# A change to a kernel

A Trainium2 kernel in Tile. Each change is traced through the code before it is run; then its result is given, and at the end why.

## The inputs

From the reference program:

~~~python
D_MODEL = 1024
BATCH = 1
SEQ = 256
DEPTH = 2
ATT_HEADS = 8
ATT_HEAD_DIM = 64
ATT_WIDTH = ATT_HEADS * ATT_HEAD_DIM
POOL_GROUPS = 4
POOL_GROUP_DIM = 64
POOL_WIDTH = POOL_GROUPS * POOL_GROUP_DIM
POOL_WINDOWS = (2, 4, 8, 16)
HGRN_HEADS = 4
HGRN_KEY_DIM = 64
HGRN_VAL_DIM = 64
HGRN_WIDTH = HGRN_HEADS * HGRN_KEY_DIM
MIX_WIDTH = ATT_WIDTH + POOL_WIDTH + HGRN_HEADS * HGRN_VAL_DIM
DILATED_GROUPS = ((128, 1), (512, 4), (2048, 16))
NUM_BUCKETS = 32
MAX_DISTANCE = 1024
HGRN_CHUNK = 64
D_FF = 2816
IN_SPLITS = (ATT_WIDTH, ATT_WIDTH, ATT_WIDTH, POOL_WIDTH,
             HGRN_WIDTH, HGRN_HEADS * HGRN_VAL_DIM, HGRN_WIDTH, HGRN_WIDTH,
             HGRN_HEADS * HGRN_VAL_DIM)
IN_COLS = sum(IN_SPLITS)
EPS = 1e-6
NEG = -1e30
kernel_name = "hybrid_dilated_pool_hgrn2_encoder"
_drawn_inputs = setup_inputs
def setup_inputs(seed: int = 0) -> dict:
    key = jax.random.key(seed)
    ks = jax.random.split(key, 20)
    nrm = lambda k, shape, sc: jax.random.normal(k, shape, jnp.float32) * sc
    return {
        "x": nrm(ks[0], (BATCH, SEQ, D_MODEL), 1.0),
        "ffn1_norm": 1.0 + nrm(ks[1], (DEPTH, D_MODEL), 0.1),
        "ffn1_w_gate": nrm(ks[2], (DEPTH, D_MODEL, D_FF), D_MODEL ** -0.5),
        "ffn1_w_up": nrm(ks[3], (DEPTH, D_MODEL, D_FF), D_MODEL ** -0.5),
        "ffn1_w_down": nrm(ks[4], (DEPTH, D_FF, D_MODEL), D_FF ** -0.5),
        "mix_norm": 1.0 + nrm(ks[5], (DEPTH, D_MODEL), 0.1),
        "w_in": nrm(ks[6], (DEPTH, D_MODEL, IN_COLS), D_MODEL ** -0.5),
        "q_norm": 1.0 + nrm(ks[7], (DEPTH, ATT_HEADS, ATT_HEAD_DIM), 0.1),
        "k_norm": 1.0 + nrm(ks[8], (DEPTH, ATT_HEADS, ATT_HEAD_DIM), 0.1),
        "rel_bias": nrm(ks[9], (NUM_BUCKETS, ATT_HEADS), 0.5),
        "pool_w": nrm(ks[10], (DEPTH, POOL_GROUPS, POOL_GROUP_DIM, POOL_GROUP_DIM), POOL_GROUP_DIM ** -0.5),
        "pool_scale": 1.0 + nrm(ks[11], (DEPTH, POOL_WIDTH), 0.1),
        "hgrn_lb_logits": nrm(ks[12], (2, DEPTH, HGRN_WIDTH), 1.0),
        "hgrn_norm": 1.0 + nrm(ks[13], (DEPTH, HGRN_VAL_DIM), 0.1),
        "w_out": nrm(ks[14], (DEPTH, MIX_WIDTH, D_MODEL), MIX_WIDTH ** -0.5),
        "ffn2_norm": 1.0 + nrm(ks[15], (DEPTH, D_MODEL), 0.1),
        "ffn2_w_gate": nrm(ks[16], (DEPTH, D_MODEL, D_FF), D_MODEL ** -0.5),
        "ffn2_w_up": nrm(ks[17], (DEPTH, D_MODEL, D_FF), D_MODEL ** -0.5),
        "ffn2_w_down": nrm(ks[18], (DEPTH, D_FF, D_MODEL), D_FF ** -0.5),
    }
def setup_inputs(seed=0):
    import zlib
    import numpy as np
    out = dict(_drawn_inputs(seed))
    spreads = {}
    factors = {'q_norm': 4.349, 'k_norm': 4.621}
    for name, (base, spread) in spreads.items():
        noise = np.random.default_rng([zlib.crc32(name.encode()), seed]).standard_normal(out[name].shape)
        drawn = base * np.exp(spread * noise) if base else spread * noise
        out[name] = __import__('jax').numpy.asarray(drawn.astype(out[name].dtype))
    for name, factor in factors.items():
        out[name] = (out[name] * factor).astype(out[name].dtype)
    return out
~~~

## The kernel

This version passes the check below. Parts that the changes do not touch are left out, as marked.

~~~python
from contextlib import ExitStack
import numpy as np
import concourse.bass as bass
import concourse.tile as tile
from concourse import mybir
F32 = mybir.dt.float32
F32R = mybir.dt.float32r
U8 = mybir.dt.uint8
AF = mybir.ActivationFunctionType
ALU = mybir.AluOpType
PSUM = bass.MemoryType.PSUM
DRAM = bass.MemoryType.DRAM
P = 128
D = 1024
T = 256
KC = D // P
DFF = 2816
NB = DFF // 256
DEPTH = 2
EPS = 1e-6
NEG = -1e30
LEVELS = (1, 2, 4, 8, 16)
C_GAIN = 0
C_QG = 48
C_KG = 56
C_PS = 64
C_HN = 68
C_LB = 70
C_PW = 78
N_PRM = C_PW + 512
K_ID = 0
K_BO = 128
K_CNT = 256
N_CST = K_CNT + 512
HALF = 1024
IN_NAMES = ("zp", "hq", "q0", "q1", "k1", "k0", "v1", "v0", "hi", "hg")
OUT_NAMES = ("pool", "a0", "a1", "rec")
TOKEN_MAJOR = ("hi", "v0", "v1")
ORDER = (
    (
        "c:0 ga c:1 c:2 gb sums c:3 uv c:4 mm:0 c:5 mm:1 c:6 up:2 nq:0 c:7 mm:2 put:0 up:4 put:1 c:8 nq:1 mm:4 "
        "c:9 up:8 put:2 c:10 mm:8 put:4 up:16 c:11 nk:0 mm:16 put:8 c:12 up:32 c:13 mm:32 put:16 c:14 up:64 c:15 "
        "sc:0 mm:64 sc:1 c:16 put:32 up:128 sc:2 c:17 pool mm:128 put:64 tr:0 tr:1 nk:1 join pv:0 c:18 put:128 c:19 sc:4 sc:5 "
        "tr:2 sc:3 sc:7 rec sc:6 tr:4 tr:3 pv:1 rnorm tr:5 tr:7 tr:6 pv:2 pv:3 o:pool o:a0 o:a1 o:rec "
    ),
    (
        "c:0 ga c:1 gb c:2 c:3 uv sums mm:0 c:4 c:5 mm:1 c:6 up:2 c:7 mm:2 put:0 c:8 nq:0 nq:1 up:4 put:1 c:9 mm:4 put:2 "
        "up:8 c:10 c:11 mm:8 put:4 up:16 c:12 nk:0 mm:16 put:8 c:13 up:32 nk:1 c:14 mm:32 put:16 c:15 up:64 sc:1 mm:64 put:32 sc:0 "
        "sc:2 up:128 c:16 mm:128 put:64 pool c:17 sc:3 tr:1 join tr:0 sc:4 put:128 c:18 rec c:19 sc:7 tr:3 tr:2 pv:0 sc:5 rnorm tr:5 "
        "tr:4 sc:6 pv:1 pv:2 o:pool tr:7 tr:6 pv:3 o:a0 o:a1 o:rec "
    ),
)
LOOK = 4
POOL_HALVES = ((3, 4, 5, 7, 8, 9, 12, 16, 20, 22, 24, 25, 27, 28, 29, 31), (2, 5, 6, 7, 8, 12, 16, 18, 19, 20, 21, 23, 24, 25, 26, 27, 28, 29, 31))
T2 = 10
FFN_HALVES = 6 * NB
IN_HALVES = 24
OUT_HALVES = 8
N_HALVES = DEPTH * (2 * FFN_HALVES + IN_HALVES + OUT_HALVES)
class Trunk:
    def __init__(self, ctx, tc, x_in, xt_in, wall, prm_in, rel_in, cst_in, cst2_in, msk_in, y_out):
# ... lines 62 to 64 left out
        pool = lambda name, bufs=1, **k: ctx.enter_context(tc.tile_pool(name=name, bufs=bufs, **k))
        self.cp = pool("const")
# ... lines 67 to 71 left out
        self.pg = pool("pg", 4, space=PSUM)
        self.py = pool("py", 4, space=PSUM)
# ... lines 74 to 78 left out
        self.x = self.cp.tile([P, 2, D], F32, name="x")
        self.prm = self.cp.tile([P, N_PRM], F32, name="prm")
        self.cst = self.cp.tile([P, N_CST], F32, name="cst")
        self.msk = self.cp.tile([P, 2 * len(LEVELS), 64], U8, name="msk")
        self.ones = self.cp.tile([P, P], F32, name="ones")
        self.bias = self.cp.tile([P, 2, 8, T], F32, name="bias")
        self.lbc = self.cp.tile([P, 3, 4], F32, name="lbc")
        self.qgs = self.cp.tile([P, 8], F32, name="qgs")
        self.xt0 = self.bias[:, 0]
        self.cp.tile([P, 16], F32, name="pad0")
        xr = xt_in.rearrange("p (k t) -> p k t", k=KC)
        nc.scalar.dma_start(self.prm[:, 0:C_PW], prm_in[:, 0:C_PW])
        w0 = self.stage_t[0] = self.stg.tile([P, HALF], F32, tag="stage", name="stage")
# ... lines 92 to 99 left out
        self.ident = self.cst[:, K_ID:K_ID + P]
        nc.scalar.dma_start(self.ident, cst_in[:, K_ID:K_ID + P])
        nc.scalar.dma_start(self.x, x_in.rearrange("p (t d) -> p t d", t=2))
        self.bones = self.cp.tile([P, P], F32R, name="bones")
        cols = self.cp.tile([P, 4], F32, name="cols")
        self.eps, self.one = (cols[:, n:n + 1] for n in range(2))
# ... lines 106 to 109 left out
    def feed_dma(self, upto):
        nc = self.nc
        while self.n_dma <= min(upto, N_HALVES - 1):
            t = self.stg.tile([P, HALF], F32, tag="stage", name="stage")
            nc.sync.dma_start(t, self.wall[self.n_dma])
            self.stage_t[self.n_dma] = t
            self.n_dma += 1
    def feed_split(self, upto):
        while self.n_split <= min(upto, N_HALVES - 1):
            self.split_part(self.n_split, 0, HALF)
            self.n_split += 1
    def split_part(self, i, c0, c1):
        nc = self.nc
        self.feed_dma(i)
        if c0 == 0:
            self.split_t[i] = (self.whl.tile([P, HALF], F32R, tag="hi", name="whi"),
                               self.whl.tile([P, HALF], F32R, tag="lo", name="wlo"))
        (hi, lo), st, s = self.split_t[i], self.stage_t[i], slice(c0, c1)
        nc.scalar.activation(hi[:, s], st[:, s], AF.Copy)
        eng = nc.gpsimd if self.on_pool(i) else nc.vector
        eng.tensor_tensor(lo[:, s], st[:, s], hi[:, s].bitcast(F32), op=ALU.subtract)
    def on_pool(self, i):
        l, n = divmod(i, N_HALVES // DEPTH)
        return n - FFN_HALVES in POOL_HALVES[l]
    def ahead(self, i):
        self.feed_dma(i + LOOK + 4)
        self.feed_split(i + LOOK)
    def mm3(self, out, wh, wl, ah, al, start, stop):
        nc = self.nc
        nc.tensor.matmul(out, lhsT=wh, rhs=ah, start=start, stop=False, skip_group_check=True)
        nc.tensor.matmul(out, lhsT=wh, rhs=al, start=False, stop=False, skip_group_check=True)
        nc.tensor.matmul(out, lhsT=wl, rhs=ah, start=False, stop=stop, skip_group_check=True)
    def mm3t(self, out, ah, al, wh, wl, start, stop):
        nc = self.nc
        nc.tensor.matmul(out, lhsT=ah, rhs=wh, start=start, stop=False, skip_group_check=True)
        nc.tensor.matmul(out, lhsT=ah, rhs=wl, start=False, stop=False, skip_group_check=True)
        nc.tensor.matmul(out, lhsT=al, rhs=wh, start=False, stop=stop, skip_group_check=True)
    def half(self, i, n):
        hi, lo = self.split_t[i]
        v = lambda t: t.rearrange("p (k c) -> p k c", k=n)
        return v(hi), v(lo)
    def gate_up(self, i0, gu):
        for q in range(4):
            self.ahead(i0 + q)
            wh, wl = self.half(i0 + q, 2)
            for tt in range(2):
                s = slice(tt * P, tt * P + P)
                for kk in range(2):
                    k = 2 * q + kk
                    self.mm3t(gu[tt], self.xh[:, k, s], self.xl[:, k, s], wh[:, kk, :], wl[:, kk, :],
                              start=(k == 0), stop=(k == KC - 1))
    def proj_pair(self, i0, accs, mid=None):
        self.ahead(i0)
        ws = [self.half(i0 + n, KC) for n in range(4)]
        order = [(kc, n) for kc in range(4) for n in range(4)] + [(kc, n) for n in range(4) for kc in range(4, KC)]
        for kc, n in order:
            if (kc, n) == (KC - 1, 1) and mid is not None:
                mid()
            wh, wl = ws[n]
            self.mm3(accs[n // 2][:, n % 2, :], wh[:, kc, :], wl[:, kc, :], self.xh[:, kc, :], self.xl[:, kc, :],
                     start=(kc == 0 and n % 2 == 0), stop=(kc == KC - 1 and n % 2 == 1))
    def proj_half(self, i, acc, c):
        self.ahead(i)
        wh, wl = self.half(i, KC)
        for kc in range(KC):
            self.mm3(acc[:, c, :], wh[:, kc, :], wl[:, kc, :], self.xh[:, kc, :], self.xl[:, kc, :],
                     start=(kc == 0 and c == 0), stop=(kc == KC - 1 and c == 1))
    def tok_half(self, i, acc, c):
        self.ahead(i)
        wh, wl = self.half(i, 4)
        for tt in range(2):
            for kk in range(4):
                k = 4 * c + kk
                self.mm3t(acc[:, tt, :], self.xh[:, k, tt * P:tt * P + P], self.xl[:, k, tt * P:tt * P + P],
                          wh[:, kk, :], wl[:, kk, :], start=(k == 0 and tt == 0), stop=(k == KC - 1 and tt == 1))
    def down(self, i, ys, ah, al, first, last, mid=None, post=None):
        for dh in range(2):
            self.ahead(i + dh)
            wh, wl = self.half(i + dh, 2)
            for tt in range(2):
                s = slice(tt * P, tt * P + P)
                for f in range(2):
                    self.mm3t(ys[2 * dh + tt], ah[:, f, s], al[:, f, s], wh[:, f, :], wl[:, f, :],
                              start=(first and f == 0), stop=(last and f == 1))
                if post is not None:
                    post(dh, tt)
            if dh == 0 and mid is not None:
                mid()
    def t2(self, name, dt=F32):
        return self.wk.tile([P, 2, T], dt, tag="t2", name=name, bufs=T2)
    def split(self, src):
        hi, lo = self.t2("hi", F32R), self.t2("lo", F32R)
        self.nc.scalar.activation(hi, src, AF.Copy)
        self.nc.vector.tensor_tensor(lo, src, hi.bitcast(F32), op=ALU.subtract)
        return hi, lo
    def new_xt(self):
        self.xh = self.xp.tile([P, KC, T], F32R, tag="xh", name="xh")
        self.xl = self.xp.tile([P, KC, T], F32R, tag="xl", name="xl")
        self.ss = self.wk.tile([P, 64], F32, tag="ss", name="ss", bufs=2)[:, 0:4]
        self.xps = {}
    def parts(self, stage, k, src):
        nc = self.nc
        g = self.prm[:, C_GAIN + stage * 8 + k:C_GAIN + stage * 8 + k + 1]
        nc.scalar.activation(self.xh[:, k, :], src, AF.Copy, scale=g)
        nc.vector.scalar_tensor_tensor(self.xl[:, k, :], src, g, self.xh[:, k, :].bitcast(F32),
                                       op0=ALU.mult, op1=ALU.subtract)
    def squares(self, stage, dh, tt):
        nc = self.nc
        sq = self.t2("sq").rearrange("p a t -> p (a t)")
        n = 2 * dh + tt
        nc.scalar.activation(sq, self.x[:, tt, dh * 512:dh * 512 + 512], AF.Square, accum_out=self.ss[:, n:n + 1])
        if n == 3 and stage % 3 != 2:
            self.tables = self.tc.keep_in_program_order(
                nc.scalar.preload_act_table_set("natural_log_exp_and_others"))
    def turn(self, stage, dh, tt):
        nc = self.nc
        for j in range(4):
            k = 4 * dh + j
            if tt == 0 and j % 2 == 0:
                self.xps[k // 2] = self.pg.tile([P, 2, T], F32, tag="g", name="xps")
            nc.tensor.transpose(self.xps[k // 2][:, j % 2, tt * P:tt * P + P], self.x[:, tt, k * P:k * P + P], self.ident)
        if tt == 1:
            for k in range(4 * dh, 4 * dh + 4):
                self.parts(stage, k, self.xps[k // 2][:, k % 2, :])
    def rms(self, rows=False):
        nc = self.nc
        rc = self.rc = self.wk.tile([P, 2], F32, tag="rc", name="rc", bufs=2)
# ... lines 237 to 239 left out
        nc.scalar.activation(rc, rc, AF.Exp, scale=-0.5)
        if rows:
            dg = self.wk.tile([P, 2, P], F32, tag="dg", name="dg", bufs=1)
            for tt in range(2):
                nc.vector.tensor_scalar(dg[:, tt, :], self.ident, rc[:, tt:tt + 1], None, op0=ALU.mult)
            ps = self.pg.tile([P, 512], F32, tag="g", name="rps")
            nc.tensor.matmul(ps[:, 0:T], lhsT=self.ones, rhs=dg.rearrange("p a t -> p (a t)"), start=True, stop=True)
            self.r = self.wk.tile([P, T], F32, tag="r", name="r", bufs=1)
            nc.scalar.activation(self.r, ps[:, 0:T], AF.Copy)
    def rb(self):
        return self.r[:, None, :].to_broadcast([P, 2, T])
    def ffn(self, stage, post):
        nc = self.nc
        i0 = self.cur
# ... lines 254 to 260 left out
        hs = {}
        ys = None
        for b in range(NB):
            if b == min(4, NB - 1) and stage == 0:
                self.setup(silu)
            gu = [self.pg.tile([P, 512], F32, tag="g", name="gu") for _ in range(2)]
# ... lines 267 to 275 left out
            def turn(h=h, b=b):
                hp = self.pg.tile([P, 2, T], F32, tag="g", name="hp")
                for f in range(2):
                    for tt in range(2):
                        nc.tensor.transpose(hp[:, f, tt * P:tt * P + P], h[:, tt, f * P:f * P + P], self.ident)
                hs[b] = self.split(hp)
            if b == 0:
                ys = [self.py.tile([P, 512], F32, tag="y", name="ya") for _ in range(4)]
# ... lines 284 to 291 left out
    def xt_hook(self, stage):
        return self.new_xt if stage < 5 else (lambda: None)
    def add(self, y, by, dh, tt, post):
        s = self.x[:, tt, dh * 512:dh * 512 + 512]
        self.nc.vector.scalar_tensor_tensor(s, y, by, s, op0=ALU.mult, op1=ALU.add)
        post(dh, tt)
    def to_stage(self, stage):
        def post(dh, tt):
            self.squares(stage, dh, tt)
            self.turn(stage, dh, tt)
        return post
    def out_part(self, dh, tt):
        yr = self.y_out.rearrange("p (t d) -> p t d", t=2)
        s = slice(dh * 512, dh * 512 + 512)
        self.nc.sync.dma_start(yr[:, tt, s], self.x[:, tt, s])
    def setup(self, after):
        nc = self.nc
        cst2 = self.mx.tile([32, 1024], F32, tag="dw", name="cst2", bufs=2)
        rel = self.mx.tile([32, 8], F32, tag="rel", name="rel")
        mskf = self.mx.tile([P, 2 * len(LEVELS), 64], F32, tag="Kp", name="mskf", bufs=2)
# ... lines 312 to 319 left out
        ps = self.pg.tile([P, 512], F32, tag="g", name="bps")
        nc.tensor.matmul(ps[0:8, :], lhsT=rel, rhs=cst2[:, 0:512], start=True, stop=True)
        brow = self.mx.tile([8, 512], F32, tag="dw", name="brow", bufs=2)
        nc.vector.tensor_tensor(brow, ps[0:8, :], cst2[0:8, 512:1024], op=ALU.add)
        dr = self.dr.tile([8, 512], F32, name="drow")
        nc.gpsimd.dma_start(dr, brow)
        skew = self.dr.tile([P, 8, 512], F32, name="skew")
        a, b = dr[:, :], skew[:, :, :]
        nc.gpsimd.dma_start(skew, bass.AP(tensor=a.tensor, offset=a.offset, ap=[[0, P], [512, 8], [1, 512]]))
        for qt in range(2):
            src = bass.AP(tensor=b.tensor, offset=b.offset + 255 - 128 * qt, ap=[[8 * 512 - 1, P], [512, 8], [1, 256]])
            nc.gpsimd.dma_start(self.bias[:, qt], src)
        nc.vector.tensor_scalar(self.qgs, self.prm[:, C_QG:C_QG + 8], 0.125, None, op0=ALU.mult)
    def lower_bounds(self):
        nc = self.nc
        l0 = self.prm[:, C_LB:C_LB + 4]
        l1 = self.prm[:, C_LB + 4:C_LB + 8]
        tl = lambda n: self.mx.tile([P, 4], F32, tag="lb" + n, name="lb" + n)
        m, e0, e1, s, lb, z = (tl(n) for n in ("m", "e0", "e1", "s", "lb", "z"))
        nc.vector.tensor_tensor(m, l0, l1, op=ALU.max)
        nc.vector.tensor_tensor(e0, l0, m, op=ALU.subtract)
        nc.vector.tensor_tensor(e1, l1, m, op=ALU.subtract)
        with self.tc.issue_after(self.tables.ins):
            nc.scalar.activation(e0, e0, AF.Exp)
            nc.scalar.activation(e1, e1, AF.Exp)
        nc.vector.tensor_tensor(s, e0, e1, op=ALU.add)
        nc.vector.reciprocal(s, s)
        nc.vector.tensor_tensor(e0, e0, s, op=ALU.mult)
        nc.vector.tensor_tensor(e1, e1, s, op=ALU.mult)
        nc.vector.tensor_tensor(lb, e0, e1, op=ALU.add)
        nc.vector.tensor_tensor(lb, lb, e0, op=ALU.subtract)
        nc.vector.tensor_scalar(e1, lb, -1.0, 1.0, op0=ALU.mult, op1=ALU.add)
        nc.vector.tensor_copy(self.lbc[:, 0, :], lb)
        nc.vector.tensor_copy(self.lbc[:, 2, :], e1)
        nc.vector.tensor_scalar(z, e1, 0.0, NEG, op0=ALU.is_le, op1=ALU.mult)
        nc.vector.tensor_scalar(e1, e1, 2.0 ** -40, None, op0=ALU.max)
        nc.scalar.activation(e1, e1, AF.Ln)
        nc.vector.tensor_tensor(self.lbc[:, 1, :], e1, z, op=ALU.add)
    def mixer(self, l):
        nc = self.nc
        mx, pg, py = self.mx, self.pg, self.py
        i0 = self.cur
        o0 = i0 + IN_HALVES
        V = {}
        def tl(tag, shape, dt=F32, **k):
            return mx.tile(shape, dt, tag=tag, name=tag, **k)
        def bank(name):
            return pg.tile([P, 2, T], F32, tag="g", name=name)
        def gates_evac(ga, gb):
            fl = V["fl"] = tl("dw", [P, 4, T], bufs=2)
            nc.vector.tensor_tensor(fl[:, 0:2, :], ga, self.rb(), op=ALU.mult)
            nc.vector.tensor_tensor(fl[:, 2:4, :], gb, self.rb(), op=ALU.mult)
        def gates_a():
            fl = V["fl"]
            ta = V["ta"] = tl("dw", [P, 4, T], bufs=2)
            nc.scalar.activation(ta, fl, AF.Abs)
            nc.scalar.activation(ta, ta, AF.Exp, scale=-1.0)
            nc.scalar.activation(ta, ta, AF.Ln, bias=self.one)
            nc.vector.scalar_tensor_tensor(ta, fl, 0.0, ta, op0=ALU.min, op1=ALU.subtract)
        def gates_b():
# ... lines 380 to 391 left out
            V["tot", 1] = f.rearrange("p h t -> p (h t)")
        def hq_evac(acc):
            q = V["q"] = tl("q", [P, 4, T])
            r = self.r[0:64, None, 0:T].to_broadcast([64, 2, T])
            r2 = self.r[64:128, None, 0:T].to_broadcast([64, 2, T])
            nc.vector.tensor_tensor(q[0:64, 0:4:2, :], acc[0:64], r, op=ALU.mult)
            nc.vector.tensor_tensor(q[64:128, 1:4:2, :], acc[64:128], r2, op=ALU.mult)
            nc.scalar.activation(q[64:128, 0:4:2, :], q[0:64, 0:4:2, :], AF.Copy)
            nc.scalar.activation(q[0:64, 1:4:2, :], q[64:128, 1:4:2, :], AF.Copy)
        def lev_init():
            q, k, f = V["q"], V["k"], V["tot", 1].rearrange("p (h t) -> p h t", h=4)
            U = V["U"] = tl("U", [P, 4, T])
            W = V["W"] = tl("W", [P, 4, T])
            a, b = slice(0, 64), slice(64, 128)
            nc.scalar.activation(W[a], k[a], AF.Copy)
            nc.scalar.activation(U[b], k[b], AF.Copy)
            nc.vector.tensor_tensor(U[a], q[a], f[a], op=ALU.mult)
            nc.vector.tensor_tensor(W[b], q[b], f[b], op=ALU.mult)
            V["tots"] = tl("dw", [P, 4 * T], bufs=2)
        def lev_up(m):
            n = 2 * T // m
            o = 4 * T - 4 * n
            old = V["tot", m // 2].rearrange("p (n c) -> p n c", c=2)
            for nm, c in (("U", 1), ("W", 0)):
                t = V[nm].rearrange("p h t -> p (h t)").rearrange("p (n c) -> p n c", c=m)[:, :, c * m // 2:(c + 1) * m // 2]
                nc.vector.tensor_tensor(t, t, old[:, :, 1 - c:2 - c].to_broadcast([P, 4 * T // m, m // 2]), op=ALU.mult)
            if m < 128:
                new = V["tot", m] = V["tots"][:, o:o + 2 * n]
                nc.vector.tensor_tensor(new[:, :, None], old[:, :, 0:1], old[:, :, 1:2], op=ALU.mult)
        def lev_mm(m):
            if m == 0:
                ps = V["ps", m] = [py.tile([P, 512], F32, tag="y", name="lev")]
            else:
                ps = V["ps", m] = [py.tile([P, 512], F32, tag="y", name="lev") for _ in range(2)]
                U, W = V["U"], V["W"]
                dirs = ((slice(0, 64), W, U), (slice(64, 128), U, W))
            for hb in range(8):
# ... lines 429 to 438 left out
                for d in range(2):
# ... lines 440 to 444 left out
                    elif b == 0:
                        s, t = (slice(e * P, e * P + P) for e in (d, 1 - d))
                        nc.tensor.matmul(ps[d][:, h * P:h * P + P], lhsT=K[p, h, s], rhs=Q[p, h, t],
                                         start=(h == 0), stop=(h == 3), skip_group_check=True)
        def lev_put(m):
            ps = V["ps", m]
            f = lambda t: t.rearrange("p a b -> p (a b)")
# ... lines 452 to 469 left out
            else:
                V["Ao"] = tl("Kp", [P, 8, P], bufs=2)
                for d in range(2):
                    nc.scalar.activation(f(V["Ao"][:, 4 * d:4 * d + 4]), ps[d], AF.Copy)
        def lev_join():
            for e in range(2):
                p = slice(e * 64, e * 64 + 64)
                nc.vector.tensor_copy(V["Ad"][p, :, p], V["A"][p])
        def rec_mm():
            ops = V["ops"] = bank("ops")
            vh = V["vh"]
            for hp in range(2):
                for e in range(2):
                    h = 2 * hp + e
                    for tb in range(2):
                        for n, sb in enumerate((tb, 1 - tb)):
                            A = V["Ad"][:, 2 * h + tb, :] if sb == tb else V["Ao"][:, 4 * sb + h, :]
# ... lines 487 to 490 left out
        def head_rs(sq, tag):
            ps = pg.tile([P, 512], F32, tag="g", name="hss")
            f = lambda t: t.rearrange("p a t -> p (a t)")
            hi, lo = self.split(sq)
            nc.tensor.matmul(ps, lhsT=self.bones, rhs=f(hi), start=True, stop=False)
            nc.tensor.matmul(ps, lhsT=self.bones, rhs=f(lo), start=False, stop=True)
            rs = self.t2(tag)
            rf = rs.rearrange("p a t -> p (a t)")
            nc.scalar.activation(rf, ps, AF.Ln, scale=1.0 / 64, bias=self.eps)
            nc.scalar.activation(rf, rf, AF.Exp, scale=-0.5)
            return rs
        def rec_norm():
            ops = V["ops"]
            sq = self.t2("sq")
            nc.scalar.activation(sq, ops, AF.Square)
            rs = head_rs(sq, "rrs")
            nc.vector.tensor_tensor(rs, rs, ops, op=ALU.mult)
            nc.vector.scalar_tensor_tensor(rs, rs, self.prm[:, C_HN + l:C_HN + l + 1], V["hg"],
                                           op0=ALU.mult, op1=ALU.mult)
            V["yrec"] = self.split(rs)
        def hg_evac(acc):
            hg = V["hg"] = tl("hg", [P, 2, T])
            t = self.t2("hgt")
            nc.vector.tensor_tensor(hg, acc, self.rb(), op=ALU.mult)
            nc.scalar.activation(t, hg, AF.Abs)
            nc.scalar.activation(t, t, AF.Exp, scale=-1.0)
            nc.scalar.activation(t, t, AF.Ln, bias=self.one)
            nc.vector.scalar_tensor_tensor(t, hg, 0.0, t, op0=ALU.min, op1=ALU.subtract)
            nc.scalar.activation(t, t, AF.Exp)
            nc.vector.tensor_tensor(hg, hg, t, op=ALU.mult)
        def qk_evac(which, j, acc):
            z = V["z" + which, j] = self.t2("z" + which)
            nc.vector.tensor_tensor(z, acc, self.rb(), op=ALU.mult)
            sq = V["sq" + which, j] = self.t2("sq")
            nc.scalar.activation(sq, z, AF.Square)
        def qk_norm(which, j):
            z = V["z" + which, j]
            rs = head_rs(V["sq" + which, j], "qrs")
            for n in range(2):
                c = 4 * l + 2 * j + n
                g = self.qgs[:, c:c + 1] if which == "q" else self.prm[:, C_KG + c:C_KG + c + 1]
                nc.vector.scalar_tensor_tensor(z[:, n, :], z[:, n, :], g, rs[:, n, :], op0=ALU.mult, op1=ALU.mult)
            if j == 0:
                V["H" + which] = tl("H" + which, [P, 8, T], F32R)
                if which == "q":
                    V["Lq"] = tl("Lq", [P, 4, T], F32R)
            H = V["H" + which]
            halves = (slice(0, 64), slice(64, 128))
            for e in range(2):
                a, b = halves[e], halves[1 - e]
                hh = H[:, 4 * j + e:4 * j + e + 3:2, :]
                nc.scalar.activation(hh[a], z[a], AF.Copy)
                if which == "q":
                    nc.vector.tensor_copy(hh[b], z[a])
                    nc.vector.tensor_tensor(V["Lq"][a, 2 * j:2 * j + 2, :], z[a], hh[a].bitcast(F32), op=ALU.subtract)
                else:
                    nc.vector.tensor_tensor(hh[b], z[a], hh[a].bitcast(F32), op=ALU.subtract)
        def tok_evac(dst, col, acc):
            for tt in range(2):
                nc.scalar.activation(dst[:, tt, col:col + T], acc[:, tt, :], AF.Copy,
                                     scale=self.rc[:, tt:tt + 1])
        def att_scores(h):
            j, e = divmod(h, 2)
            p = slice(e * 64, e * 64 + 64)
            sc = bank("sc")
            for qt in range(2):
                s = slice(qt * P, qt * P + P)
                nc.tensor.matmul(sc[:, qt, :], lhsT=V["Hq"][:, h, s], rhs=V["Hk"][:, h, :],
                                 start=(qt == 0), stop=False, skip_group_check=True)
                nc.tensor.matmul(sc[:, qt, :], lhsT=V["Lq"][p, j, s], rhs=V["Hk"][p, h, :],
                                 start=False, stop=(qt == 1), skip_group_check=True)
            pt = V["P", h] = self.t2("P")
            st = V["st", h] = tl("st", [P, 8], bufs=3)
            for qt in range(2):
                nc.vector.tensor_tensor_reduce(pt[:, qt, :], sc[:, qt, :], self.bias[:, qt, h, :], scale=1.0,
                                               scalar=-3.0e38, op0=ALU.add, op1=ALU.max, accum_out=st[:, qt:qt + 1])
            nc.vector.tensor_scalar(st[:, 2:4], st[:, 0:2], -1.0, None, op0=ALU.mult)
            for qt in range(2):
                nc.scalar.activation(pt[:, qt, :], pt[:, qt, :], AF.Exp, bias=st[:, 2 + qt:3 + qt],
                                     accum_out=st[:, 4 + qt:5 + qt])
            nc.vector.reciprocal(st[:, 6:8], st[:, 4:6])
            for qt in range(2):
                nc.vector.tensor_scalar(pt[:, qt, :], pt[:, qt, :], st[:, 6 + qt:7 + qt], None, op0=ALU.mult)
        def att_tr(h):
            pt = V["P", h]
            tp = bank("tp")
            for kt in range(2):
                for qt in range(2):
                    nc.tensor.transpose(tp[:, kt, qt * P:qt * P + P], pt[:, qt, kt * P:kt * P + P], self.ident)
            pT = V["PT", h] = self.t2("PT")
            nc.scalar.activation(pT, tp, AF.Copy)
        def att_pv(hp):
            va = V["va"]
            if hp % 2 == 0:
# ... lines 585 to 592 left out
            if hp % 2 == 1:
                V["yatt", hp // 2] = self.split(pv)
        def zp_evac(acc):
            u = V["u"] = tl("u", [P, 2, T + 32])
            nc.gpsimd.memset(u[:, :, 0:16], 0.0)
            nc.gpsimd.memset(u[:, :, T + 16:T + 32], 0.0)
            nc.vector.tensor_tensor(u[:, :, 16:16 + T], acc, self.rb(), op=ALU.mult)
        def pool_sums():
            u = V["u"]
            s2 = tl("Kp", [P, 2, T + 32], bufs=2)
# ... lines 603 to 614 left out
            nc.gpsimd.tensor_tensor(pm, pm, u[:, :, 16:16 + T], op=ALU.subtract)
        def pool_out():
            ps = bank("pps")
            for n in range(2):
                c = C_PW + (2 * l + n) * P
                nc.tensor.matmul(ps[:, n, :], lhsT=self.prm[:, c:c + P], rhs=V["pm"][:, n, :], start=(n == 0),
                                 stop=(n == 1), skip_group_check=True)
            yh, yl = V["ypool"] = self.t2("yh", F32R), self.t2("yl", F32R)
            for n in range(2):
                sc = self.prm[:, C_PS + 2 * l + n:C_PS + 2 * l + n + 1]
                nc.scalar.activation(yh[:, n, :], ps[:, n, :], AF.Copy, scale=sc)
                nc.vector.scalar_tensor_tensor(yl[:, n, :], ps[:, n, :], sc, yh[:, n, :].bitcast(F32),
                                               op0=ALU.mult, op1=ALU.subtract)
        ga, gb = bank("ga"), bank("gb")
        self.proj_pair(i0, (ga, gb), mid=lambda: self.rms(rows=True))
# ... lines 630 to 634 left out
        ev = {
            "hq": hq_evac, "zp": zp_evac, "hg": hg_evac,
            "q0": lambda a: qk_evac("q", 0, a), "q1": lambda a: qk_evac("q", 1, a),
            "k0": lambda a: qk_evac("k", 0, a), "k1": lambda a: qk_evac("k", 1, a),
            "hi": lambda a: tok_evac(V["vh"], 0, a),
            "v0": lambda a: tok_evac(V["va"], 0, a), "v1": lambda a: tok_evac(V["va"], T, a),
        }
        acc = {}
        def take(n):
            nm, c = IN_NAMES[n // 2], n % 2
            if c == 0:
                acc[nm] = bank(nm)
            (self.tok_half if nm in TOKEN_MAJOR else self.proj_half)(i0 + 4 + n, acc[nm], c)
            if c == 1:
                ev[nm](acc[nm])
        ys = []
        def out(nm):
            n = OUT_NAMES.index(nm)
            if n == 0:
                ys.extend(py.tile([P, 512], F32, tag="y", name="wo") for _ in range(4))
            src = V["yatt", int(nm[1])] if nm[0] == "a" else V["y" + nm]
            last = n == len(OUT_NAMES) - 1
            if last:
                self.new_xt()
            post = lambda dh, tt: self.add(ys[2 * dh + tt], 1.0, dh, tt, self.to_stage(3 * l + 2))
            self.down(o0 + 2 * n, ys, *src, first=n == 0, last=last, post=post if last else None)
        do = {
            "c": take, "ga": gates_a, "gb": gates_b, "uv": lev_init, "up": lev_up, "mm": lev_mm,
            "put": lev_put, "join": lev_join, "sums": pool_sums, "pool": pool_out, "nq": lambda j: qk_norm("q", j),
            "nk": lambda j: qk_norm("k", j), "sc": att_scores, "tr": att_tr, "pv": att_pv, "rec": rec_mm,
            "rnorm": rec_norm, "o": out,
        }
        for step in ORDER[l].split():
# ... lines 668 to 687 left out
def trunk_kernel(tc, *aps):
    with ExitStack() as ctx:
        ctx.enter_context(tc.manual_schedule(engines={mybir.EngineType.SP}))
        Trunk(ctx, tc, *aps).body()
def _cols(w):
    n = w.shape[1] // P
    return w.reshape(KC, P, n, P).transpose(2, 1, 0, 3).reshape(n, P, HALF)
def _toks(w):
    n = w.shape[1] // 256
    return w.reshape(2, 4, P, n, 256).transpose(3, 0, 2, 1, 4).reshape(2 * n, P, HALF)
def _pairs(g, u):
    v = lambda w: w.reshape(4, 2, P, NB, 256).transpose(3, 0, 2, 1, 4)
    return np.concatenate([v(g), v(u)], axis=-1).reshape(4 * NB, P, HALF)
def _rows(w):
    n = w.shape[0] // 256
    return w.reshape(n, 2, P, 2, 512).transpose(0, 3, 2, 1, 4).reshape(2 * n, P, HALF)
def _in_order():
    a = np.arange
    part = lambda o: a(o, o + 256)
    ff, fb = part(2304), part(2560)
    gates = np.concatenate([np.concatenate([ff[64 * h:64 * h + 64], fb[64 * h:64 * h + 64]]) for h in range(4)])
    cols = dict(q0=part(0), q1=part(256), k0=part(512), k1=part(768), v0=part(1024), v1=part(1280), zp=part(1536),
                hq=part(1792), hi=part(2048), hg=part(2816))
    return [("gates", gates)] + [(n, cols[n]) for n in IN_NAMES]
def _out_order():
    a = np.arange
    rows = dict(a0=a(0, 256), a1=a(256, 512), pool=a(512, 768), rec=a(768, 1024))
    return np.concatenate([rows[n] for n in OUT_NAMES])
def _pack(inp):
    wall = np.empty((N_HALVES, P, HALF), np.float32)
    n = 0
    def put(a):
        nonlocal n
        wall[n:n + len(a)] = a
        n += len(a)
    for l in range(DEPTH):
        for part in ("ffn1", "mix", "ffn2"):
            if part == "mix":
                for nm, cols in _in_order():
                    put((_toks if nm in TOKEN_MAJOR else _cols)(inp["w_in"][l][:, cols]))
                put(_rows(inp["w_out"][l][_out_order()]))
                continue
            gu = _pairs(inp[part + "_w_gate"][l], inp[part + "_w_up"][l])
# ... lines 731 to 736 left out
    prm = np.zeros((P, N_PRM), np.float32)
    for l in range(DEPTH):
        for s, nm in enumerate(("ffn1_norm", "mix_norm", "ffn2_norm")):
            c = C_GAIN + (3 * l + s) * 8
            prm[:, c:c + 8] = inp[nm][l].reshape(8, P).T
        prm[:, C_QG + 4 * l:C_QG + 4 * l + 4] = inp["q_norm"][l].reshape(4, P).T
        prm[:, C_KG + 4 * l:C_KG + 4 * l + 4] = inp["k_norm"][l].reshape(4, P).T
        prm[:, C_PS + 2 * l:C_PS + 2 * l + 2] = inp["pool_scale"][l].reshape(2, P).T
        prm[0:64, C_HN + l] = inp["hgrn_norm"][l]
        prm[64:128, C_HN + l] = inp["hgrn_norm"][l]
# ... lines 747 to 771 left out
    cst2 = np.zeros((32, 1024), np.float32)
    cst2[buck, np.arange(511)] = 1.0
# ... lines 774 to 778 left out
def kernel(**inputs):
    import concourse.bacc as bacc
    from concourse.bass_utils import run_bass_kernel_spmd
    inp = {k: np.asarray(v) for k, v in inputs.items()}
    x, xt, wall, prm = _pack(inp)
    cst, cst2, msk = _constants()
    arrays = dict(x=x, x_t=xt, w_all=wall, params=prm, rel=np.ascontiguousarray(inp["rel_bias"]), cst=cst, cst2=cst2, msk=msk)
    nc = bacc.Bacc("TRN2", target_bir_lowering=False, num_devices=1)
    args = [nc.dram_tensor(n, a.shape, mybir.dt.from_np(a.dtype), kind="ExternalInput").ap() for n, a in arrays.items()]
    args.append(nc.dram_tensor("y_t", (P, 2 * D), F32, kind="ExternalOutput").ap())
# ... lines 789 to 794 left out
~~~

## The check

Each version is built for the chip and then run in the instruction-level simulator with its race detector on. The run must end, and the outputs must be finite and agree with the reference within bounds. A version can fail by a data race, a semaphore race, a deadlock, NaN or inf, wrong values, a read of memory that it has not written, or a refusal by the build. The simulator fills memory that was never written with NaN and refuses most reads of bytes that still belong to an earlier tile. Tile gives a tile its slot at its first write; tiles of one tag take their slots in the order in which the code first writes them, while other ready work may be reordered; a deadlock over slots is found when the kernel is built.

## Change 1, to the kernel above

~~~diff
--- before.py
+++ after.py
@@ -33,21 +33,22 @@
 K_CNT = 256
 N_CST = K_CNT + 512
 HALF = 1024
-IN_NAMES = ("zp", "hq", "q0", "q1", "k1", "k0", "v1", "v0", "hi", "hg")
-OUT_NAMES = ("pool", "a0", "a1", "rec")
-TOKEN_MAJOR = ("hi", "v0", "v1")
+IN_NAMES = ("zp", "hq", "q", "k", "hi", "hg", "v")
+OUT_NAMES = ("pool", "rec", "a0", "a1")
+WIDE = ("q", "k", "v")
+IN_STEPS = [(nm, c) for nm in IN_NAMES for c in range(4 if nm in WIDE else 2)]
 ORDER = (
     (
-        "c:0 ga c:1 c:2 gb sums c:3 uv c:4 mm:0 c:5 mm:1 c:6 up:2 nq:0 c:7 mm:2 put:0 up:4 put:1 c:8 nq:1 mm:4 "
-        "c:9 up:8 put:2 c:10 mm:8 put:4 up:16 c:11 nk:0 mm:16 put:8 c:12 up:32 c:13 mm:32 put:16 c:14 up:64 c:15 "
-        "sc:0 mm:64 sc:1 c:16 put:32 up:128 sc:2 c:17 pool mm:128 put:64 tr:0 tr:1 nk:1 join pv:0 c:18 put:128 c:19 sc:4 sc:5 "
-        "tr:2 sc:3 sc:7 rec sc:6 tr:4 tr:3 pv:1 rnorm tr:5 tr:7 tr:6 pv:2 pv:3 o:pool o:a0 o:a1 o:rec "
+        "c:0 ga c:1 c:2 gb sums c:3 uv c:4 mm:0 c:5 mm:1 put:0 up:2 c:6 mm:2 put:1 c:7 up:4 ns:q mm:4 put:2 c:8 up:8 nq:0 "
+        "c:9 nq:1 mm:8 put:4 up:16 c:10 mm:16 put:8 c:11 ns:k up:32 c:12 nk:0 mm:32 put:16 sc:0 c:13 nk:1 up:64 "
+        "sc:1 c:14 mm:64 put:32 up:128 sc:2 c:15 mm:128 put:64 join tr:0 tr:1 put:128 sc:3 c:16 tr:2 tr:3 rec pool c:17 "
+        "rnorm tr:4 tr:5 c:18 tr:6 tr:7 o:pool c:19 pv:0 pv:1 pv:2 o:rec pv:3 o:a0 o:a1 "
     ),
     (
-        "c:0 ga c:1 gb c:2 c:3 uv sums mm:0 c:4 c:5 mm:1 c:6 up:2 c:7 mm:2 put:0 c:8 nq:0 nq:1 up:4 put:1 c:9 mm:4 put:2 "
-        "up:8 c:10 c:11 mm:8 put:4 up:16 c:12 nk:0 mm:16 put:8 c:13 up:32 nk:1 c:14 mm:32 put:16 c:15 up:64 sc:1 mm:64 put:32 sc:0 "
-        "sc:2 up:128 c:16 mm:128 put:64 pool c:17 sc:3 tr:1 join tr:0 sc:4 put:128 c:18 rec c:19 sc:7 tr:3 tr:2 pv:0 sc:5 rnorm tr:5 "
-        "tr:4 sc:6 pv:1 pv:2 o:pool tr:7 tr:6 pv:3 o:a0 o:a1 o:rec "
+        "c:0 ga c:1 c:2 gb sums c:3 uv c:4 mm:0 c:5 mm:1 put:0 up:2 c:6 mm:2 put:1 c:7 up:4 ns:q mm:4 put:2 c:8 up:8 nq:0 "
+        "c:9 nq:1 mm:8 put:4 up:16 c:10 mm:16 put:8 c:11 ns:k up:32 c:12 nk:0 mm:32 put:16 sc:0 c:13 nk:1 up:64 "
+        "sc:1 c:14 mm:64 put:32 up:128 sc:2 c:15 mm:128 put:64 join tr:0 tr:1 put:128 sc:3 c:16 tr:2 tr:3 rec pool c:17 "
+        "rnorm tr:4 tr:5 c:18 tr:6 tr:7 o:pool c:19 pv:0 pv:1 pv:2 o:rec pv:3 o:a0 o:a1 "
     ),
 )
 LOOK = 4
@@ -182,6 +183,15 @@
                 k = 4 * c + kk
                 self.mm3t(acc[:, tt, :], self.xh[:, k, tt * P:tt * P + P], self.xl[:, k, tt * P:tt * P + P],
                           wh[:, kk, :], wl[:, kk, :], start=(k == 0 and tt == 0), stop=(k == KC - 1 and tt == 1))
+    def wide_half(self, i, accs, c):
+        self.ahead(i)
+        wh, wl = self.half(i, 2)
+        for tt in range(2):
+            s = slice(tt * P, tt * P + P)
+            for kk in range(2):
+                k = 2 * c + kk
+                self.mm3t(accs[tt], self.xh[:, k, s], self.xl[:, k, s], wh[:, kk, :], wl[:, kk, :],
+                          start=(k == 0), stop=(k == KC - 1))
     def down(self, i, ys, ah, al, first, last, mid=None, post=None):
         for dh in range(2):
             self.ahead(i + dh)
@@ -320,7 +330,7 @@
         ps = self.pg.tile([P, 512], F32, tag="g", name="bps")
         nc.tensor.matmul(ps[0:8, :], lhsT=rel, rhs=cst2[:, 0:512], start=True, stop=True)
         brow = self.mx.tile([8, 512], F32, tag="dw", name="brow", bufs=2)
-        nc.vector.tensor_tensor(brow, ps[0:8, :], cst2[0:8, 512:1024], op=ALU.add)
+        nc.vector.scalar_tensor_tensor(brow, ps[0:8, :], -1.0, cst2[0:8, 512:1024], op0=ALU.mult, op1=ALU.subtract)
         dr = self.dr.tile([8, 512], F32, name="drow")
         nc.gpsimd.dma_start(dr, brow)
         skew = self.dr.tile([P, 8, 512], F32, name="skew")
@@ -329,7 +339,8 @@
         for qt in range(2):
             src = bass.AP(tensor=b.tensor, offset=b.offset + 255 - 128 * qt, ap=[[8 * 512 - 1, P], [512, 8], [1, 256]])
             nc.gpsimd.dma_start(self.bias[:, qt], src)
-        nc.vector.tensor_scalar(self.qgs, self.prm[:, C_QG:C_QG + 8], 0.125, None, op0=ALU.mult)
+        nc.vector.scalar_tensor_tensor(self.qgs, self.prm[:, C_QG:C_QG + 8], -0.125, self.prm[:, C_KG:C_KG + 8],
+                                       op0=ALU.mult, op1=ALU.mult)
     def lower_bounds(self):
         nc = self.nc
         l0 = self.prm[:, C_LB:C_LB + 4]
@@ -518,55 +529,60 @@
             nc.vector.scalar_tensor_tensor(t, hg, 0.0, t, op0=ALU.min, op1=ALU.subtract)
             nc.scalar.activation(t, t, AF.Exp)
             nc.vector.tensor_tensor(hg, hg, t, op=ALU.mult)
-        def qk_evac(which, j, acc):
-            z = V["z" + which, j] = self.t2("z" + which)
-            nc.vector.tensor_tensor(z, acc, self.rb(), op=ALU.mult)
-            sq = V["sq" + which, j] = self.t2("sq")
-            nc.scalar.activation(sq, z, AF.Square)
-        def qk_norm(which, j):
-            z = V["z" + which, j]
-            rs = head_rs(V["sq" + which, j], "qrs")
+        def qk_evac(which, accs):
+            ss = V["ss" + which] = tl("hs", [P, 2, 8], bufs=2)
+            for tt in range(2):
+                z = V["z" + which, tt] = self.t2("z" + which).rearrange("p a t -> p (a t)")
+                nc.scalar.activation(z, accs[tt], AF.Copy, scale=self.rc[:, tt:tt + 1])
+                sq = self.t2("sq").rearrange("p a t -> p (a t)")
+                nc.scalar.activation(sq, z, AF.Square)
+                nc.vector.tensor_reduce(ss[:, tt, :], sq.rearrange("p (h c) -> p h c", c=64), axis=mybir.AxisListType.X, op=ALU.add)
+            nc.scalar.activation(ss, ss, AF.Ln, scale=1.0 / 64, bias=self.eps)
+            nc.scalar.activation(ss, ss, AF.Exp, scale=-0.5)
+        def qk_scale(which):
+            for tt in range(2):
+                z = V["z" + which, tt].rearrange("p (h c) -> p h c", c=64)
+                nc.vector.tensor_tensor(z, z, V["ss" + which][:, tt, :, None].to_broadcast([P, 8, 64]), op=ALU.mult)
+        def qk_turn(which, j):
+            H, L = (V[nm + which] if j else V.setdefault(nm + which, tl(nm + which, [P, 4, T], F32R)) for nm in "HL")
+            tp = bank("tp")
             for n in range(2):
-                c = 4 * l + 2 * j + n
-                g = self.qgs[:, c:c + 1] if which == "q" else self.prm[:, C_KG + c:C_KG + c + 1]
-                nc.vector.scalar_tensor_tensor(z[:, n, :], z[:, n, :], g, rs[:, n, :], op0=ALU.mult, op1=ALU.mult)
-            if j == 0:
-                V["H" + which] = tl("H" + which, [P, 8, T], F32R)
-                if which == "q":
-                    V["Lq"] = tl("Lq", [P, 4, T], F32R)
-            H = V["H" + which]
-            halves = (slice(0, 64), slice(64, 128))
-            for e in range(2):
-                a, b = halves[e], halves[1 - e]
-                hh = H[:, 4 * j + e:4 * j + e + 3:2, :]
-                nc.scalar.activation(hh[a], z[a], AF.Copy)
-                if which == "q":
-                    nc.vector.tensor_copy(hh[b], z[a])
-                    nc.vector.tensor_tensor(V["Lq"][a, 2 * j:2 * j + 2, :], z[a], hh[a].bitcast(F32), op=ALU.subtract)
-                else:
-                    nc.vector.tensor_tensor(hh[b], z[a], hh[a].bitcast(F32), op=ALU.subtract)
-        def tok_evac(dst, col, acc):
+                for tt in range(2):
+                    c = (2 * j + n) * P
+                    nc.tensor.transpose(tp[:, n, tt * P:tt * P + P], V["z" + which, tt][:, c:c + P], self.ident)
+            s = slice(2 * j, 2 * j + 2)
+            if which == "k":
+                nc.scalar.activation(H[:, s, :], tp, AF.Copy)
+                nc.vector.tensor_tensor(L[:, s, :], tp, H[:, s, :].bitcast(F32), op=ALU.subtract)
+                return
+            for n in range(2):
+                i = 2 * j + n
+                g = self.qgs[:, 4 * l + i:4 * l + i + 1]
+                nc.scalar.activation(H[:, i, :], tp[:, n, :], AF.Copy, scale=g)
+                nc.vector.scalar_tensor_tensor(L[:, i, :], tp[:, n, :], g, H[:, i, :].bitcast(F32),
+                                               op0=ALU.mult, op1=ALU.subtract)
+        def tok_evac(dst, accs):
             for tt in range(2):
-                nc.scalar.activation(dst[:, tt, col:col + T], acc[:, tt, :], AF.Copy,
-                                     scale=self.rc[:, tt:tt + 1])
-        def att_scores(h):
-            j, e = divmod(h, 2)
-            p = slice(e * 64, e * 64 + 64)
-            sc = bank("sc")
+                nc.scalar.activation(dst[:, tt, :], accs[tt], AF.Copy, scale=self.rc[:, tt:tt + 1])
+        def att_scores(hp):
+            sc = [bank("sc") for _ in range(2)]
             for qt in range(2):
                 s = slice(qt * P, qt * P + P)
-                nc.tensor.matmul(sc[:, qt, :], lhsT=V["Hq"][:, h, s], rhs=V["Hk"][:, h, :],
-                                 start=(qt == 0), stop=False, skip_group_check=True)
-                nc.tensor.matmul(sc[:, qt, :], lhsT=V["Lq"][p, j, s], rhs=V["Hk"][p, h, :],
-                                 start=False, stop=(qt == 1), skip_group_check=True)
+                for n, (a, b) in enumerate(("HH", "HL", "LH")):
+                    for e in range(2):
+                        p = slice(e * 64, e * 64 + 64)
+                        nc.tensor.matmul(sc[e][:, qt, :], lhsT=V[a + "q"][p, hp, s], rhs=V[b + "k"][p, hp, :],
+                                         start=(qt == 0 and n == 0), stop=(qt == 1 and n == 2), skip_group_check=True)
+            for e in range(2):
+                softmax(2 * hp + e, sc[e])
+        def softmax(h, sc):
             pt = V["P", h] = self.t2("P")
-            st = V["st", h] = tl("st", [P, 8], bufs=3)
+            st = tl("st", [P, 8], bufs=3)
             for qt in range(2):
                 nc.vector.tensor_tensor_reduce(pt[:, qt, :], sc[:, qt, :], self.bias[:, qt, h, :], scale=1.0,
-                                               scalar=-3.0e38, op0=ALU.add, op1=ALU.max, accum_out=st[:, qt:qt + 1])
-            nc.vector.tensor_scalar(st[:, 2:4], st[:, 0:2], -1.0, None, op0=ALU.mult)
+                                               scalar=3.0e38, op0=ALU.add, op1=ALU.min, accum_out=st[:, qt:qt + 1])
             for qt in range(2):
-                nc.scalar.activation(pt[:, qt, :], pt[:, qt, :], AF.Exp, bias=st[:, 2 + qt:3 + qt],
+                nc.scalar.activation(pt[:, qt, :], pt[:, qt, :], AF.Exp, scale=-1.0, bias=st[:, qt:qt + 1],
                                      accum_out=st[:, 4 + qt:5 + qt])
             nc.vector.reciprocal(st[:, 6:8], st[:, 4:6])
             for qt in range(2):
@@ -634,18 +650,17 @@
         V["vh"] = tl("vh", [P, 2, T])
         ev = {
             "hq": hq_evac, "zp": zp_evac, "hg": hg_evac,
-            "q0": lambda a: qk_evac("q", 0, a), "q1": lambda a: qk_evac("q", 1, a),
-            "k0": lambda a: qk_evac("k", 0, a), "k1": lambda a: qk_evac("k", 1, a),
-            "hi": lambda a: tok_evac(V["vh"], 0, a),
-            "v0": lambda a: tok_evac(V["va"], 0, a), "v1": lambda a: tok_evac(V["va"], T, a),
+            "q": lambda a: qk_evac("q", a), "k": lambda a: qk_evac("k", a), "v": lambda a: tok_evac(V["va"], a),
+            "hi": lambda a: tok_evac(V["vh"], (a[:, 0, :], a[:, 1, :])),
         }
         acc = {}
         def take(n):
-            nm, c = IN_NAMES[n // 2], n % 2
+            nm, c = IN_STEPS[n]
+            wide = nm in WIDE
             if c == 0:
-                acc[nm] = bank(nm)
-            (self.tok_half if nm in TOKEN_MAJOR else self.proj_half)(i0 + 4 + n, acc[nm], c)
-            if c == 1:
+                acc[nm] = [pg.tile([P, 512], F32, tag="g", name=nm) for _ in range(2)] if wide else bank(nm)
+            (self.wide_half if wide else self.tok_half if nm == "hi" else self.proj_half)(i0 + 4 + n, acc[nm], c)
+            if c == (3 if wide else 1):
                 ev[nm](acc[nm])
         ys = []
         def out(nm):
@@ -660,8 +675,8 @@
             self.down(o0 + 2 * n, ys, *src, first=n == 0, last=last, post=post if last else None)
         do = {
             "c": take, "ga": gates_a, "gb": gates_b, "uv": lev_init, "up": lev_up, "mm": lev_mm,
-            "put": lev_put, "join": lev_join, "sums": pool_sums, "pool": pool_out, "nq": lambda j: qk_norm("q", j),
-            "nk": lambda j: qk_norm("k", j), "sc": att_scores, "tr": att_tr, "pv": att_pv, "rec": rec_mm,
+            "put": lev_put, "join": lev_join, "sums": pool_sums, "pool": pool_out, "ns": qk_scale, "nq": lambda j: qk_turn("q", j),
+            "nk": lambda j: qk_turn("k", j), "sc": att_scores, "tr": att_tr, "pv": att_pv, "rec": rec_mm,
             "rnorm": rec_norm, "o": out,
         }
         for step in ORDER[l].split():
@@ -695,6 +710,8 @@
 def _toks(w):
     n = w.shape[1] // 256
     return w.reshape(2, 4, P, n, 256).transpose(3, 0, 2, 1, 4).reshape(2 * n, P, HALF)
+def _wides(w):
+    return w.reshape(4, 2, P, 512).transpose(0, 2, 1, 3).reshape(4, P, HALF)
 def _pairs(g, u):
     v = lambda w: w.reshape(4, 2, P, NB, 256).transpose(3, 0, 2, 1, 4)
     return np.concatenate([v(g), v(u)], axis=-1).reshape(4 * NB, P, HALF)
@@ -706,8 +723,7 @@
     part = lambda o: a(o, o + 256)
     ff, fb = part(2304), part(2560)
     gates = np.concatenate([np.concatenate([ff[64 * h:64 * h + 64], fb[64 * h:64 * h + 64]]) for h in range(4)])
-    cols = dict(q0=part(0), q1=part(256), k0=part(512), k1=part(768), v0=part(1024), v1=part(1280), zp=part(1536),
-                hq=part(1792), hi=part(2048), hg=part(2816))
+    cols = dict(q=a(0, 512), k=a(512, 1024), v=a(1024, 1536), zp=part(1536), hq=part(1792), hi=part(2048), hg=part(2816))
     return [("gates", gates)] + [(n, cols[n]) for n in IN_NAMES]
 def _out_order():
     a = np.arange
@@ -724,7 +740,7 @@
         for part in ("ffn1", "mix", "ffn2"):
             if part == "mix":
                 for nm, cols in _in_order():
-                    put((_toks if nm in TOKEN_MAJOR else _cols)(inp["w_in"][l][:, cols]))
+                    put((_wides if nm in WIDE else _toks if nm == "hi" else _cols)(inp["w_in"][l][:, cols]))
                 put(_rows(inp["w_out"][l][_out_order()]))
                 continue
             gu = _pairs(inp[part + "_w_gate"][l], inp[part + "_w_up"][l])
~~~

### Trace

1. The hunks, in the diff's order.
- Constants and `ORDER`: `IN_NAMES` has seven names, `WIDE` and `IN_STEPS` are new, `OUT_NAMES` moves `rec` to second, and both layers get one new step order.
- `wide_half`: matmuls into two banks of tag `g`, N=512, four weight halves.
- `setup`: `brow` is negated; `qgs` becomes -0.125 times q gain times k gain.
- `qk_evac`, `qk_scale`, `qk_turn`: z is token-major in two `t2` tiles, with new tag `hs`; tags `Hq`, `Lq`, `Hk`, `Lk` are [P,4,T]; transposes go through a `g` bank.
- `tok_evac`, `att_scores`, `softmax`: a head pair per call, two `g` banks, two `t2` tiles; min replaces max.
- `ev`, `take`, `do`: dispatch. `_wides`, `_in_order`, `_pack`: host layout.

2. Do the step numbers match the halves? `IN_STEPS` gives zp 0-1, hq 2-3, q 4-7, k 8-11, hi 12-13, hg 14-15, v 16-19. That is 20 halves, plus 4 for the gates, so `IN_HALVES = 24` holds. `_wides` reshapes rows as (4,2,P,512), so half c holds k = 2c+kk with 512 columns. `wide_half` reads `self.half(i, 2)` with `k = 2 * c + kk`: c=0 gives k 0,1; c=2 gives 4,5; c=3 gives 6,7, and `stop=(k == KC - 1)` falls on the last. Each accumulator is one full 2 KiB bank with its own start. The layout closes. `_out_order` follows `OUT_NAMES`, and `ORDER` ends `o:rec pv:3 o:a0 o:a1`, so index 3 is last as `out` expects.

3. Is the sign consistent? `brow` is -1·ps - cst2 = -(ps + cst2). `qgs` carries -0.125, so the scores are negated too. The reduce with `op1=ALU.min` gives minus the true maximum, and `AF.Exp, scale=-1.0, bias=st[:, qt:qt + 1]` gives exp(true - max). The k gain may be folded into q, because both gains are per column of the same head and `prm` stores them with the same `reshape(4, P).T`. For i = 2j+n, `4 * l + i` is the right column. k itself needs no gain. The values close.

4. Are the new operands legal? `wide_half` streams 512 columns into one bank. `scalar_tensor_tensor` on `brow` has one PSUM input and one from SBUF, within the Trainium skill's PSUM limit of one PSUM tensor input per VectorE instruction; so do the `L` writes in `qk_turn`. In `att_scores` the two e values use different row halves of the array, but write `sc[0]` and `sc[1]`, separate tiles and banks, so two row tiles never write one bank. `H` and `L` shrink from 20 T-rows to 16, and `hs` adds 128 bytes, so space does not grow.

5. Does each read have its writer? sc:0 and sc:1 read `Hk` rows 0 and 1, both written by nk:0. sc:2 follows nk:1. nq:0 and nq:1 precede both. tr:0 to tr:7 follow the `P` tiles of sc:0 to sc:3. pv:0 follows c:19, where `va` is filled. `V["st", h]` is no longer stored; `att_pv` is partly left out, and no printed line reads it. The parsing of `ns:q` in `mixer` is left out.

6. Do the four `g` banks suffice? During c:4 to c:7 q holds two. During c:8 to c:11 k holds two, and nq:0 and nq:1 pass through the others. During c:16 to c:19 v holds two; `rec` takes a third (`ops`), `pool` takes the fourth and gives it back after its evacuation. `rnorm` then takes the fourth as `hss`. The count fits, provided `hss` can be written and read.

7. Do the ten `t2` slots suffice? The tag is unchanged at `T2 = 10`. Live tiles in code order:
- After c:7: zq0, zq1; freed by nq:1. After c:11: zk0, zk1; freed by nk:1.
- sc:0, sc:1, sc:2: P0 to P5, six live. c:15's `hgt` is temporary.
- tr:0, tr:1: PT0 and PT1 replace P0 and P1, six live.
- sc:3: P6, P7, eight live.
- tr:2, tr:3: PT2 and PT3 replace P2 and P3, still eight.
- `pool`: `yh` and `yl`, ten live.
Whether `pm` in the partly hidden `pool_sums` uses this tag is not shown; it is dead after pool's matmuls, so the ten stand without it.

8. What does `rnorm` need next? `sq = self.t2("sq")`, then `head_rs` calls `self.split(sq)`, which creates `hi` and `lo`. The write of `lo` reads both `sq` and `hi`: `tensor_tensor(lo, src, hi.bitcast(F32), ...)`. So sq, hi and lo are alive together: three slots, with none free. Which of the ten can be released before `lo` is written?

9. P4 to P7 are released by the transposes of tr:4 to tr:7. Those write `tp = bank("tp")`, tag `g`, and come after `rnorm` in `ORDER`. `hss` is also tag `g`, and its first write is the `bones` matmul on `hi`. First writes of one tag keep code order, so tp of tr:4 waits for `hss`. `hss` waits for `hi`, and `hi` for `sq`. The transposes being otherwise ready does not help: P4 to P7 stay held.

10. PT0 to PT3 are released by pv:0 and pv:1, which also follow `rnorm`. The accumulator of `att_pv` is partly left out. If it is a `g` bank, it is behind `hss` and behind tp. If it is a `y` bank, it is behind the four `ys` that o:pool allocates first, and those live until the adds in o:a1, which need `yatt`. Either way PT0 to PT3 stay held until after `rnorm`.

11. `yh` and `yl` are released by the matmuls of o:pool. These write tag `y`, whose `lev` tiles end with put:128, and other ready work may be reordered, so they can run ahead of `rnorm`. That frees two slots at most: one for `sq`, one for `hi`. `lo` still finds eight held plus `sq` and `hi`, ten in all.

12. Check the count against the passing order. In layer 0 the old order had at `rnorm` yp (2), yatt (2), PT4 and P5 to P7: eight. Three more make eleven, which an early o:pool brings down to nine. In layer 1 it had yp (2), PT2, PT3, P4, P5, P7: seven, and three make ten. Both fit under the same rule, while pv:0 (and in layer 0 pv:1) had released its PT tiles before `rnorm`. The new order puts all pv steps after c:19, and even the best reordering leaves 8 + 3 = 11 on ten slots.

13. Could `sq` be freed sooner? Its last reader is the write of `lo` itself. Could `hi`? Its matmul can run, but `lo` also reads `hi`. So the cycle is: `lo` waits for a slot of P4 to P7 or PT0 to PT3; those wait for tp or pv; tp waits for `hss` in tag order. The `hss` bank itself is kept occupied because its second matmul, `stop=True`, reads `lo`. An exact refinement of step 9: `hss` can get its first write once `hi` exists, through the first matmul, so tp could follow in tag order if a bank were free.

14. Is a bank free then? Live in `g`: v holds two until c:19, `ops` one until `rs*ops`, `hss` one until Ln, which needs `lo`. That is four. The v banks can be finished: c:17 to c:19 need weights, `xh` and `xl`, and `tok_evac` writes `va`, not `t2`. But the matmuls of c:18 and c:19 can proceed ahead of `rnorm` only by reordering; then v's two banks free and tp of tr:4 could be written, releasing P4. So with both o:pool and c:18, c:19 hoisted over the stalled `rnorm`, an escape exists on paper. o:pool's weights are halves 24 and 25 of the mixer, behind those of c:18 and c:19, so in-order weight feeding does not forbid it.

15. Does that escape hold? It needs PE to issue the first `bones` matmul, then the transposes of tr:4, and the o:pool matmuls, with c:17 to c:19 anywhere ahead of those transposes, all before the second `bones` matmul. `whl` slots recycle as these matmuls finish. ScalarE must evacuate v while VectorE's write of `lo` waits. Whether a scheduler waiting on a slot hoists that much is not shown. In layer 0 the passing order already needed one hoist, but a shallower one.

16. Weighing. Arithmetic, layout, sign and operand rules close. The one serious fault is the `t2` tag: ten live tiles at `rnorm` with three more needed at once, and the holders queued behind `hss` in tag `g` with all four banks taken. It is not certain on every conceivable schedule (step 14), but the escape needs deep reordering across two tags. The forecast is a deadlock over slots, found at build.

Verdict before the run: it deadlocks (chance of passing: 35 in 100).

### Result

The version passed the check.

## Why change 1 passed

A near version was refused by the build:

~~~text
AssertionError: matmul: the stationary operand (lhsT) lowers to [[512, 128], [0, 2], [1, 64]], which must be a [K, M] pattern with exactly one free dimension (got 3 dims including the partition dim); slice or rearrange lhsT so its free dims merge (the compiler back end: "RHS AP can only have one free dimension")
  line 699, in body: self.mixer(l)
  line 682, in mixer: do[nm](*([int(arg) if arg.isdigit() else arg] if arg else []))
  line 676, in <lambda>: "put": lev_put, "join": lev_join, "sums": pool_sums, "pool": pool_out, "ns": qk_scale, "nq": lambda j: qk_turn("q", j),
  line 554, in qk_turn: nc.tensor.transpose(tp[:, n, tt * P:tt * P + P],
~~~

From that version to this one (the hunks that bear on the fault; 6 others are left out):

~~~diff
--- before.py
+++ after.py
@@ -545,36 +545,38 @@
                 nc.vector.tensor_tensor(z, z, V["ss" + which][:, tt, :, None].to_broadcast([P, 8, 64]), op=ALU.mult)
         def qk_turn(which, j):
-            for nm in ("Hq", "Lq") if which == "q" else ("Hk",):
-                if nm not in V:
-                    V[nm] = tl(nm, [P, 8, T], F32R)
+            H, L = (V[nm + which] if j else V.setdefault(nm + which, tl(nm + which, [P, 4, T], F32R)) for nm in "HL")
             tp = bank("tp")
             for n in range(2):
                 for tt in range(2):
-                    c = (2 * j + n) * 64
-                    nc.tensor.transpose(tp[:, n, tt * P:tt * P + P],
-                                        V["z" + which, tt][:, None, c:c + 64].to_broadcast([P, 2, 64]), self.ident)
+                    c = (2 * j + n) * P
+                    nc.tensor.transpose(tp[:, n, tt * P:tt * P + P], V["z" + which, tt][:, c:c + P], self.ident)
+            s = slice(2 * j, 2 * j + 2)
             if which == "k":
-                hk, b = V["Hk"][:, 2 * j:2 * j + 2, :], slice(64, 128)
-                nc.scalar.activation(hk, tp, AF.Copy)
-                nc.vector.tensor_tensor(hk[b], tp[b], hk[b].bitcast(F32), op=ALU.subtract)
+                nc.scalar.activation(H[:, s, :], tp, AF.Copy)
+                nc.vector.tensor_tensor(L[:, s, :], tp, H[:, s, :].bitcast(F32), op=ALU.subtract)
                 return
             for n in range(2):
-                h = 2 * j + n
-                g = self.qgs[:, 8 * l + h:8 * l + h + 1]
-                nc.scalar.activation(V["Hq"][:, h, :], tp[:, n, :], AF.Copy, scale=g)
-                nc.vector.scalar_tensor_tensor(V["Lq"][:, h, :], tp[:, n, :], g, V["Hq"][:, h, :].bitcast(F32),
+                i = 2 * j + n
+                g = self.qgs[:, 4 * l + i:4 * l + i + 1]
+                nc.scalar.activation(H[:, i, :], tp[:, n, :], AF.Copy, scale=g)
+                nc.vector.scalar_tensor_tensor(L[:, i, :], tp[:, n, :], g, H[:, i, :].bitcast(F32),
                                                op0=ALU.mult, op1=ALU.subtract)
         def tok_evac(dst, accs):
             for tt in range(2):
                 nc.scalar.activation(dst[:, tt, :], accs[tt], AF.Copy, scale=self.rc[:, tt:tt + 1])
-        def att_scores(h):
-            sc = bank("sc")
+        def att_scores(hp):
+            sc = [bank("sc") for _ in range(2)]
             for qt in range(2):
                 s = slice(qt * P, qt * P + P)
-                for n, q in enumerate((V["Hq"], V["Lq"])):
-                    nc.tensor.matmul(sc[:, qt, :], lhsT=q[:, h, s], rhs=V["Hk"][:, h, :],
-                                     start=(qt == 0 and n == 0), stop=(qt == 1 and n == 1), skip_group_check=True)
+                for n, (a, b) in enumerate(("HH", "HL", "LH")):
+                    for e in range(2):
+                        p = slice(e * 64, e * 64 + 64)
+                        nc.tensor.matmul(sc[e][:, qt, :], lhsT=V[a + "q"][p, hp, s], rhs=V[b + "k"][p, hp, :],
+                                         start=(qt == 0 and n == 0), stop=(qt == 1 and n == 2), skip_group_check=True)
+            for e in range(2):
+                softmax(2 * hp + e, sc[e])
+        def softmax(h, sc):
             pt = V["P", h] = self.t2("P")
-            st = V["st", h] = tl("st", [P, 8], bufs=3)
+            st = tl("st", [P, 8], bufs=3)
             for qt in range(2):
                 nc.vector.tensor_tensor_reduce(pt[:, qt, :], sc[:, qt, :], self.bias[:, qt, h, :], scale=1.0,
~~~

The easiest place to break was the new transpose in `qk_turn`. The near version passed `V["z" + which, tt][:, None, c:c + 64].to_broadcast([P, 2, 64])` as the data operand. The message shows how it lowered, `[[512, 128], [0, 2], [1, 64]]`: partitions, a step of 0 counted twice, then 64 columns. The deciding rule comes from the message: lhsT must have exactly one free dimension, and a step-0 dim cannot merge with the next.

This version reads `[:, c:c + P]` with `c = (2 * j + n) * P`. The starts are 0, 128, 256 and 384 in 512 columns, each one unit-step run of 128.

The 128 output partitions then hold two different heads instead of one head twice. So `H` and `L` become `[P, 4, T]`, and `att_scores` takes a pair through `p = slice(e * 64, e * 64 + 64)` with separate low parts. The two row halves write separate tiles, `sc[0]` and `sc[1]`, so they cannot access the same PSUM bank at the same time, which the Trainium skill's PSUM page rules out for different row tiles.

Slots of `t2` were the other risk. The build finished, so Tile found an order. Likely `o:pool` and `c:18`, `c:19` ran ahead of the waiting `lo` write; no run shows which order it was.

On a chip. No chip run of this version is shown, and a pass in the simulator leaves that open.

The trace in hindsight. Step 16 went wrong. It ranked "a deadlock over slots, found at build" first although steps 14 and 15 had found a legal escape, and it assumed without checking that the scheduler would not take it. Code order binds the first writes of one tag, while other ready work may be reordered. Once the first `bones` matmul has written `hss`, the `v` banks can finish at `c:19`, a tp bank is free, and tr:4 can release P4 for `lo`.

Step 12's "even the best reordering leaves 8 + 3 = 11" is false for the same reason. So is step 13's cycle, which held only while the `v` banks stayed taken. Step 9's wait of tp was already narrowed in step 13. Step 15 lists the `o:pool` matmuls after the first `bones` matmul, but they must come before it: by step 11, `sq` and `hi` take the slots that `yh` and `yl` give up. The counts of ten live tiles, and of eight and seven in the old order, recount correctly in code order.

Step 4 asked "Are the new operands legal?" but never visited `nc.tensor.transpose(..., V["z" + which, tt][:, c:c + P], self.ident)`, whose data operand is the stationary one. Its single free dimension is plain in the printed slice.

To carry over. When a change feeds new slices to a PE transpose, check that the data operand, which is lhsT, has one mergeable free dimension, because a broadcast dim beside another free dim is refused. In a count of Tile slots, call a deadlock only when no permitted reordering of other ready work frees a slot.
